# A change to a kernel

A Trainium2 kernel in Tile. Each change is traced through the code before it is run; then its result is given, and at the end why.

## The inputs

From the reference program:

~~~python
D_MODEL = 1024
BATCH = 1
SEQ = 512
DEPTH = 2
GRID_W = 64
CTX_LEN = 256
N_MIXERS = 2
N_MLA = (DEPTH + 1) // 2
N_HYENA = DEPTH // 2
MLA_HEADS = 16
QK_NOPE = 64
QK_ROPE = 32
QK_DIM = QK_NOPE + QK_ROPE
V_HEAD = 64
Q_LORA = 512
KV_LORA = 256
ROPE_THETA = 10000.0
Q_BLOCK = 128
HY_BANDS = 16
HY_POS_DIM = 1 + 2 * HY_BANDS
HY_FILTER_HIDDEN = 64
HY_DECAY_SLOW = math.log(100.0) / 1.5
HY_DECAY_FAST = math.log(100.0) / 0.3
HY_FILTER_INIT = 0.02
D_FF = 2816
EPS = 1e-6
F32 = jnp.float32
kernel_name = 'hybrid_mla_hyena_prefix_dit'
~~~

The reference program's inputs, by name, type and shape:

~~~text
x: float32 [1, 512, 1024]
c: float32 [1, 1024]
ctx: float32 [1, 256, 1024]
c_ctx: float32 [1024]
mod_w: float32 [2, 1024, 6144]
mod_b: float32 [2, 6144]
norm_mix_g: float32 [2, 1024]
norm_ffn_g: float32 [2, 1024]
mla_w_dq: float32 [1, 1024, 512]
mla_g_q: float32 [1, 512]
mla_w_uq: float32 [1, 512, 1536]
mla_w_dkv: float32 [1, 1024, 288]
mla_g_kv: float32 [1, 256]
mla_w_uk: float32 [1, 256, 1024]
mla_w_uv: float32 [1, 256, 1024]
mla_w_o: float32 [1, 1024, 1024]
hy_w_in: float32 [1, 1024, 3072]
hy_b_in: float32 [1, 3072]
hy_conv_w: float32 [1, 3, 3072]
hy_conv_b: float32 [1, 3072]
hy_f_w1: float32 [1, 33, 64]
hy_f_b1: float32 [1, 64]
hy_f_freq1: float32 [1, 64]
hy_f_w2: float32 [1, 64, 64]
hy_f_b2: float32 [1, 64]
hy_f_freq2: float32 [1, 64]
hy_f_w3: float32 [1, 64, 2048]
hy_decay: float32 [1, 1024]
hy_d_bias: float32 [1, 1024]
hy_w_out: float32 [1, 1024, 1024]
hy_b_out: float32 [1, 1024]
ffn_w_up: float32 [2, 1024, 5632]
ffn_conv_w: float32 [2, 3, 5632]
ffn_conv_b: float32 [2, 5632]
ffn_w_down: float32 [2, 2816, 1024]
final_g: float32 [1024]
~~~

## The kernel

This version passes the check below. Parts that the changes do not touch are left out, as marked.

~~~python
import math
from contextlib import ExitStack
import concourse.bass as bass
import concourse.tile as tile
from concourse import mybir
from concourse._compat import with_exitstack
F32 = mybir.dt.float32
F32R = mybir.dt.float32r
I32 = mybir.dt.int32
AF = mybir.ActivationFunctionType
ALU = mybir.AluOpType
AX = mybir.AxisListType
PSUM = bass.MemoryType.PSUM
DRAM = bass.MemoryType.DRAM
P = 128
D = 1024
NC = D // P
T = 512
TC = 256
TK = T + TC
HEADS = 16
DFF = 2816
NE = 2
HK = 6
NFF = DFF // P
NFH = NFF // 2
EPS = 1e-6
ATT_SCALE = 1.0 / math.sqrt(96.0)
VEC = [
    ("c", 8), ("cctx", 8), ("modb0", 48), ("modb1", 48),
    ("gmix0", 8), ("gmix1", 8), ("gffn0", 8), ("gffn1", 8),
    ("gq", 4), ("gkv", 2),
# ... lines 33 to 37 left out
VOFF = {}
_o = 0
for _n, _w in VEC:
    VOFF[_n] = (_o, _w)
    _o += _w
NV = _o
CST = [("ident", 128), ("perm", 128), ("tneg", 4), ("sgn", 1)]
COFF = {}
_o = 0
for _n, _w in CST:
    COFF[_n] = (_o, _w)
    _o += _w
NCST = _o
@with_exitstack
def hybrid_kernel(ctx, tc, A, out):
    nc = tc.nc
    dma = nc.sync.dma_start
    act = nc.scalar.activation
    stt = nc.vector.scalar_tensor_tensor
    vtt = nc.vector.tensor_tensor
    vts = nc.vector.tensor_scalar
    lane = {"after": None, "since": None}
    def mm(*args, **kw):
        i = nc.tensor.matmul(*args, **kw)
        in_order(lane["after"], i)
        if lane["since"] is not None:
            lane["since"].append(i)
        return i
    gp = ctx.enter_context(tc.tile_pool(name="gp", bufs=1, side="right"))
    wp = ctx.enter_context(tc.tile_pool(name="wp", bufs=2, side="right"))
    hp = ctx.enter_context(tc.tile_pool(name="hp", bufs=1, side="left"))
    dr = ctx.enter_context(tc.tile_pool(name="dr", bufs=1, space=DRAM))
    psum = [None, 0, 0]
    def in_order(prev, cur):
        if prev is not None:
            info = mybir.DependencyInfo(mybir.DependencyClass.NoSync, mybir.DependencyReason.DATA)
            tc.add_manual_dep(cur.ins, prev.ins.name, info, reason="issue order")
        return cur
    def pst(name):
        return psum[0].tile([P, 512], F32, tag="ps", name=name, bufs=psum[1])
    def pso(name):
        return psum[0].tile([P, 512], F32, tag="o", name=name, bufs=psum[2])
    def psum_pool(stack, name, n, o=2):
        psum[:] = [stack.enter_context(tc.tile_pool(name=name, bufs=1, space=PSUM, reuse_waits="tile")), n, o]
    vec = gp.tile([P, NV], F32, name="vec")
    cst = gp.tile([P, NCST], F32, name="cst")
    dma(out=cst, in_=A["cst"])
    dma(out=vec, in_=A["vec"])
    def V(name, a=0, b=None):
        o, w = VOFF[name]
        return vec[:, o + a:o + (w if b is None else b)]
    def K(name):
        o, w = COFF[name]
        return cst[:, o:o + w]
    ident = K("ident")
    ident_r = gp.tile([P, P], F32R, name="ident_r")
    perm_r = gp.tile([P, P], F32R, name="perm_r")
    nc.vector.tensor_copy(out=ident_r, in_=ident)
    nc.vector.tensor_copy(out=perm_r, in_=K("perm"))
    ones = gp.tile([P, P], F32, name="ones")
    nc.gpsimd.memset(ones, 1.0)
    modc = gp.tile([P, 2, 48, 2], F32, name="modc")
    gsc = gp.tile([P, 5, 8], F32, name="gsc")
    hcc = gp.tile([P, 3, 24], F32, name="hcc")
    sc = gp.tile([P, 8, 32], F32, name="sc")
    nc.gpsimd.memset(sc, 0.0)
    act(out=sc[:, :, 0], in_=V("c"), func=AF.Silu)
    act(out=sc[:, :, 1], in_=V("cctx"), func=AF.Silu)
    fspec = dr.tile([4, 2, P, 2, 2, 256], F32, name="fspec")
    xspill = dr.tile([P, NC, T], F32, name="xspill")
    hpar = {}
    hi_of = lambda t, out: nc.scalar.copy(out=out, in_=t)
    def split_w(src, n):
        wr = wp.tile([P, 2048], F32, tag="wr", name="wr", bufs=3)
        dma(out=wr[:, :n], in_=src)
        wh = wp.tile([P, 2048], F32R, tag="wh", name="wh", bufs=2)
        wl = wp.tile([P, 2048], F32R, tag="wl", name="wl", bufs=2)
        for a in range(0, n, 1024):
            c = slice(a, min(a + 1024, n))
            nc.scalar.copy(out=wh[:, c], in_=wr[:, c])
            vtt(out=wl[:, c], in0=wr[:, c], in1=wh[:, c], op=ALU.subtract)
        return wh, wl
    def wcols(w, kc, cols):
        return w[:, :kc * cols].rearrange("p (k m) -> p k m", m=cols)
    def mm3(ps, ah, al, bh, bl, first, last):
        mm(ps, lhsT=ah, rhs=bh, start=first, stop=False)
        mm(ps, lhsT=ah, rhs=bl, start=False, stop=False)
        return mm(ps, lhsT=al, rhs=bh, start=False, stop=last)
    def gemm(jobs, rh, rl, nk, parts=(slice(None),), halfway=None):
        for i, c in enumerate(parts):
            for group in (jobs,) if i == 0 else (jobs[:2], jobs[2:]):
                for k in range(nk):
                    for ps, wh, wl, c0 in group:
                        m = mm3(ps[:, c], wh[:, k, c0:c0 + P], wl[:, k, c0:c0 + P], rh(k)[:, c], rl(k)[:, c],
                                k == 0, k == nk - 1)
                    if halfway and k == nk // 2 - 1:
                        halfway(m)
    class Mods:
        def __init__(self, groups):
            self.todo = [(l, u, n, k) for l, u, n in groups for k in range(NC)]
            self.due = self.gate = self.ready = None
            self.age = 0
        def load(self, k0, pool, tag, bufs):
            l, u, n, k = k0
            w = pool.tile([P, 2048], F32, tag=tag, name="mw", bufs=bufs)[:, :n * 1024]
            dma(out=w, in_=A["modw"][l, k * P:(k + 1) * P, u * 1024:(u + n) * 1024])
            return w
        def rows(self, lhsT, w, n, first, last):
            if first:
                self.p = psum[0].tile([P, 512], F32, tag="m", name="modp", bufs=1)
            c = n * 256
            for g in range(4):
                in_order(self.gate, mm(self.p[32 * g:32 * g + 32, :c], lhsT=lhsT, rhs=w[:, g * c:(g + 1) * c], start=first, stop=last))
        def columns(self, l, u, n, ns, pool):
            nj = 2 * n
            ev = pool.tile([P, 512], F32, tag="sq", name="ev", bufs=2)[:, :nj * P]
            nc.scalar.copy(out=ev, in_=self.p[:, :nj * P])
            q = pst("modq")[:, :nj * P]
            for j in range(nj):
                nc.tensor.transpose(out=q[:, j * P:(j + 1) * P], in_=ev[:, j * P:(j + 1) * P], identity=ident)
            c0, c1 = u * 8, (u + n) * 8
            mb = V(f"modb{l}", c0, c1).rearrange("p (g j o) -> p g j o", j=nj, o=1)
            qv = q.rearrange("p (j g r) -> p g j r", j=nj, g=4)[:, :, :, 0:ns]
            mo = modc[:, l, c0:c1, 0:ns].rearrange("p (g j) s -> p g j s", j=nj)
            vtt(out=mo, in0=qv, in1=mb.broadcast_to([P, 4, nj, ns]), op=ALU.add)
        def step_pe(self, n, ws, pool, ahead=0):
            for _ in range(min(n, len(self.todo))):
                l, u, n, k = self.todo.pop(0)
                self.rows(sc[:, k, :], ws.pop(0), n, k == 0, k == NC - 1)
                if k == NC - 1:
                    self.columns(l, u, n, 2, pool)
                if ahead and len(self.todo) >= ahead:
                    ws.append(self.load(self.todo[ahead - 1], pool, "mw", ahead))
        def flush(self):
            self.finish()
            if self.due:
                acc, *group = self.due
                self.due = None
                self.rows(ones[:, 0:32], acc, group[2], True, True)
                self.ready = group
        def finish(self):
            if self.ready:
                l, u, n, pool = self.ready
                self.ready = None
                self.columns(l, u, n, 1, pool)
        def step(self, n, pool, bufs, after):
            self.age += 1
            self.finish()
            if self.age > 1:
                self.flush()
            for _ in range(min(n, len(self.todo))):
                k0 = self.todo.pop(0)
                l, u, n, k = k0
                w = self.load(k0, pool, "mw", bufs)
                if k == 0:
                    self.acc = pool.tile([P, 2048], F32, tag="macc", name="macc", bufs=2)[:, :n * 1024]
                    i = vts(out=self.acc, in0=w, scalar1=sc[:, k, 0:1], scalar2=None, op0=ALU.mult)
                else:
                    i = stt(out=self.acc, in0=w, scalar=sc[:, k, 0:1], in1=self.acc, op0=ALU.mult, op1=ALU.add)
                in_order(after, i)
                if k == NC - 1:
                    self.due = (self.acc, l, u, n, pool)
                    self.age = 0
    def mcol(l, which, j, s=0):
        return modc[:, l, which * 8 + j, s:s + 1]
    def make_gs(slot, l, which, gname, s=0):
        stt(out=gsc[:, slot, :], in0=modc[:, l, which * 8:which * 8 + 8, s], scalar=1.0, in1=V(gname),
            op0=ALU.add, op1=ALU.mult)
    class Norm:
        def __init__(self, n, nt, dim, tmp, halves=1):
            self.n, self.nt, self.dim, self.tmp = n, nt, dim, tmp
            self.nh, self.nth = halves, nt // halves
            self.j = [0] * halves
            self.last = [None] * halves
            self.due, self.n_add = [], 0
            self.cols = [pso("cols") for _ in range(halves)]
        def flush(self, lag=0):
            while self.due and self.due[0][0] <= self.n_add - lag:
                self.colsum(*self.due.pop(0)[1:])
        def colsum(self, src, h, first, last):
            for t in range(self.nth):
                m = mm(self.cols[h][:, t:t + 1], lhsT=src[:, t * P:(t + 1) * P], rhs=ones[:, 0:1],
                       start=first and t == 0, stop=last and t == self.nth - 1)
                self.last[h] = in_order(self.last[h], m)
        def add(self, xj, h=None):
            self.n_add += 1
            self.flush(self.nh)
            n, w = self.n, self.nth * P
            hs = list(range(self.nh)) if h is None else [h]
            j = self.j[hs[0]]
            for i in hs:
                self.j[i] += 1
            if j == 0 and n > 2:
                self.acc = self.tmp.tile([P, self.nt * P], F32, tag="sqa", name="sqa", bufs=1)
                act(out=self.acc, in_=xj, func=AF.Square)
                return
            sq = self.tmp.tile([P, self.nt * P], F32, tag="sq", name="sq", bufs=2)[:, :w * len(hs)]
            if j < n - 1 and n > 2:
                act(out=sq, in_=xj, func=AF.Square)
                acc = self.acc[:, hs[0] * w:hs[-1] * w + w]
                nc.gpsimd.tensor_tensor(out=acc, in0=acc, in1=sq, op=ALU.add)
                if j == n - 2:
                    for i in hs:
                        self.due.append((self.n_add, self.acc[:, i * w:(i + 1) * w], i, True, False))
                return
            vtt(out=sq, in0=xj, in1=xj, op=ALU.mult)
            for i, q in enumerate(hs):
                self.due.append((self.n_add, sq[:, i * w:(i + 1) * w], q, j == 0, j == n - 1))
        def finish(self, bc, h=0, after=None, mm_after=None):
            if mm_after is not None:
                self.last = [mm_after] * self.nh
            self.flush()
            nt, tmp = self.nth, self.tmp
            v = tmp.tile([P, 3, 8], F32, tag="rsq", name="rsq", bufs=2)
            vv, y, t_ = v[:, 0, :nt], v[:, 1, :nt], v[:, 2, :nt]
            in_order(after, vts(out=vv, in0=self.cols[h][:, :nt], scalar1=1.0 / self.dim, scalar2=EPS, op0=ALU.mult,
                                op1=ALU.add))
            vts(out=y.bitcast(I32), in0=vv.bitcast(I32), scalar1=-0.5, scalar2=float(0x5F3759DF), op0=ALU.mult,
                op1=ALU.add)
            for _ in range(3):
                stt(out=t_, in0=y, scalar=-0.5, in1=y, op0=ALU.mult, op1=ALU.mult)
                vtt(out=t_, in0=t_, in1=vv, op=ALU.mult)
                stt(out=y, in0=t_, scalar=1.5, in1=y, op0=ALU.add, op1=ALU.mult)
            dg = tmp.tile([P, self.nt * P], F32, tag="sq", name="dg", bufs=2)
            for t in range(nt):
                vts(out=dg[:, t * P:(t + 1) * P], in0=ident, scalar1=y[:, t:t + 1], scalar2=None, op0=ALU.mult)
            n = nt * P // len(bc)
            for i, b in enumerate(bc):
                in_order(mm_after, mm(b, lhsT=ones, rhs=dg[:, i * n:(i + 1) * n], start=True, stop=True))
    def rstd_bc(chunks, nt, dim, tmp, bc, after=None):
        nm = Norm(len(chunks), nt, dim, tmp)
        for xj in chunks:
            nm.add(xj)
        nm.finish(bc, 0, after)
    def modulated(xj, gs, bc, sh, hi, lo, tmp, n):
        t = tmp.tile([P, n], F32, tag="hx", name="hx", bufs=2)
        stt(out=t, in0=xj, scalar=gs, in1=bc, op0=ALU.mult, op1=ALU.mult)
        act(out=hi, in_=t, func=AF.Identity, bias=sh, scale=1.0)
        return stt(out=lo, in0=t, scalar=sh, in1=hi, op0=ALU.add, op1=ALU.subtract)
    def scaled(xj, g, bc, hi, lo, tmp, n):
        t = tmp.tile([P, n], F32, tag="hx", name="hx", bufs=2)
        stt(out=t, in0=xj, scalar=g, in1=bc, op0=ALU.mult, op1=ALU.mult)
        nc.scalar.copy(out=hi, in_=t)
        vtt(out=lo, in0=t, in1=hi, op=ALU.subtract)
    def conv3(p, z, w0, w1, w2, b):
        act(out=z, in_=p, func=AF.Identity, bias=b, scale=w1)
        stt(out=z[:, 1:T], in0=p[:, 0:T - 1], scalar=w0, in1=z[:, 1:T], op0=ALU.mult, op1=ALU.add)
        stt(out=z[:, 0:T - 1], in0=p[:, 1:T], scalar=w2, in1=z[:, 0:T - 1], op0=ALU.mult, op1=ALU.add)
    def new_h(name):
        hh = hp.tile([P, NC, T], F32R, tag="hh", name=name + "h")
        hl = hp.tile([P, NC, T], F32R, tag="hl", name=name + "l")
        return hh, hl
    TH = (slice(0, T // 2), slice(T // 2, T))
    class ToH:
        def __init__(self, x, nm, slot, l, shw, tmp, name):
            self.x, self.nm, self.tmp, self.name = x, nm, tmp, name
            self.slot, self.l, self.shw = slot, l, shw
            self.cuts = TH if nm.nh == 2 else (slice(0, T),)
            self.n = T // nm.nh
            self.bc = []
        def prep(self, mm_after=None):
            i = len(self.bc)
            self.bc.append(pso("bc")[:, :self.n])
            self.nm.finish([self.bc[i]], i, None, mm_after)
        def run(self):
            while len(self.bc) < len(self.cuts):
                self.prep()
            hh, hl = new_h(self.name)
            for i, c in enumerate(self.cuts):
                for j in range(NC):
                    self.end = modulated(self.x[:, j, c], gsc[:, self.slot, j:j + 1], self.bc[i], mcol(self.l, self.shw, j),
                              hh[:, j, c], hl[:, j, c], self.tmp, self.n)
            return hh, hl
    def sin_of(ps, b, f, pool, outt, n):
        a = pool.tile([P, T], F32, tag="ff", name="sa", bufs=2)[:, :n]
        r = pool.tile([P, T], F32, tag="ff", name="sn", bufs=2)[:, :n]
# ... lines 314 to 317 left out
        vts(out=a, in0=ps, scalar1=b, scalar2=f, op0=ALU.add, op1=ALU.mult)
        vts(out=r, in0=a, scalar1=1.0 / (2 * math.pi), scalar2=big, op0=ALU.mult, op1=ALU.add)
        vts(out=r, in0=r, scalar1=big, scalar2=None, op0=ALU.subtract)
# ... lines 321 to 323 left out
    def load_dft(pool, src, shape, tag, bufs, name, sub=vtt):
        raw = pool.tile([P] + shape, F32, tag=tag, name="dftraw", bufs=bufs)
        dma(out=raw, in_=src)
        hi = pool.tile([P] + shape, F32R, name=name + "h")
        lo = pool.tile([P] + shape, F32R, name=name + "l")
        nc.scalar.copy(out=hi, in_=raw)
        sub(out=lo, in0=raw, in1=hi, op=ALU.subtract)
        return hi, lo
    def filter_phase(early, between, mods):
        with tc.tile_pool(name="fp", bufs=1, side="left", reuse_waits="tile") as fp:
            zt = fp.tile([33, T], F32, tag="win", name="zt", bufs=2)
            w1 = fp.tile([33, 64], F32, name="w1")
            w2 = fp.tile([P, P], F32, name="w2")
            w3 = wp.tile([P, D], F32, tag="wr", name="w3", bufs=3)
            w3h = fp.tile([P, D], F32R, name="w3h")
            w3l = fp.tile([P, D], F32R, name="w3l")
            db = fp.tile([P, D], F32, name="db")
            dec = fp.tile([P, D], F32, name="dec")
# ... lines 342 to 347 left out
            H = T // 2
# ... lines 349 to 351 left out
            h1 = fp.tile([P, H], F32, tag="win", name="h1", bufs=2)
            sin_of(p1, V("fb1"), V("ff1"), fp, h1, H)
            h2 = fp.tile([P, T], F32, tag="fee", name="h2", bufs=1)
            hs = [[fp.tile([P, T], F32R, name=f"hs{a}{b}") for b in range(2)] for a in range(2)]
# ... lines 356 to 370 left out
            ME = load_dft(fp, A["dft"][:, 0:4], [4, P], "fs", 3, "dfte", nc.gpsimd.tensor_tensor)
            MO = [load_dft(fp, A["odft"][ci], [2, 2, P], "fs", 3, f"dfto{ci}", nc.gpsimd.tensor_tensor) for ci in range(2)]
# ... lines 373 to 375 left out
            for hf in range(2):
# ... lines 377 to 379 left out
                for t in range(4):
                    win = fp.tile([P, 512], F32, tag="win", name="win", bufs=2)
                    act(out=win, in_=dec[:, cs], func=AF.Exp, scale=K("tneg")[:, t:t + 1])
                    for a in range(2):
# ... lines 384 to 386 left out
                        f = fp.tile([P, 512], F32, tag="ff", name="ff", bufs=2)
                        vtt(out=f, in0=ps, in1=win, op=ALU.mult)
                        nc.scalar.copy(out=pq[a][0][:, t, :], in_=f)
                        (vtt if a else nc.gpsimd.tensor_tensor)(out=pq[a][1][:, t, :], in0=f, in1=pq[a][0][:, t, :],
                                                            op=ALU.subtract)
                    between()
                for ci in range(2):
                    pa, pb = pst("fa"), pst("fb")
                    for i, ps in enumerate((pa, pb)):
                        mm3(ps, ME[0][:, 2 * i + ci, :], ME[1][:, 2 * i + ci, :], pq[ci][0][:, 2 * i, :],
                            pq[ci][1][:, 2 * i, :], True, True)
                    e = fp.tile([P, 512], F32, tag="fee", name="fee", bufs=1)
                    if ci == 0:
                        stt(out=e, in0=pa, scalar=1.0 / 512, in1=db[:, cs], op0=ALU.mult, op1=ALU.add)
                    else:
                        act(out=e, in_=pa, func=AF.Copy, scale=1.0 / 512)
                    ev = [fp.tile([P, 512], F32, tag=f"fev{kt}", name="fev", bufs=1) for kt in range(2)]
                    stt(out=ev[0], in0=pb, scalar=1.0 / 512, in1=e, op0=ALU.mult, op1=ALU.add)
                    stt(out=ev[1], in0=pb, scalar=(2 * ci - 1) / 512, in1=e, op0=ALU.mult,
                        op1=ALU.subtract if ci else ALU.add)
                    between()
                    for kt in range(2):
# ... lines 409 to 412 left out
                        fs = fp.tile([P, 2, 512], F32, tag="fs", name="fs", bufs=3)
                        for si in range(2):
                            stt(out=fs[:, si, :], in0=po, scalar=(1 - 2 * si) / 512, in1=ev[kt], op0=ALU.mult, op1=ALU.add)
                        for qh in range(2):
                            dma(out=fspec[2 * hf + qh, kt][:, :, ci, :], in_=fs[:, :, qh * 256:qh * 256 + 256])
                        if kt:
                            between()
    vst = [dr.tile([4, P, 6, P], F32, name=f"vst{i}") for i in range(2)]
    rst = [[dr.tile([2, T], F32, name=f"rst{a}{p}") for p in range(HEADS // 2)] for a in range(2)]
    def mla():
        L = {}
        with ExitStack() as st:
            a1 = st.enter_context(tc.tile_pool(name="a1", bufs=1, side="left"))
            x = a1.tile([P, NC, T], F32, tag="x", name="x")
            xc = a1.tile([P, NC, TC], F32, tag="xc", name="xc")
            psum_pool(st, "pa", 5)
            mods = Mods([(0, 0, 2), (0, 2, 2)])
            slots = [(wp, "wh", 2), (wp, "wh", 2), (wp, "wl", 2), (wp, "wl", 2), (a1, "mw", 2), (a1, "mw", 2),
                     (wp, "wr", 3), (wp, "wr", 3)]
            ws = []
            def early():
                ws.extend(mods.load(mods.todo[k], *slots[k]) for k in range(NE))
            def ahead():
                ws.extend(mods.load(mods.todo[k], a1, "mw", 2) for k in range(2))
            def first_loads():
                ws.extend(mods.load(mods.todo[k], *slots[k]) for k in range(NE, 4))
                for i in range(4):
                    dma(out=x[:, 2 * i:2 * i + 2, :], in_=A["x"][:, 2 * i:2 * i + 2, :])
                ws.extend(mods.load(mods.todo[k], *slots[k]) for k in range(4, 8))
                dma(out=xc, in_=A["ctx"])
            nm = Norm(NC, 4, D, a1)
            hooks, started, wk = [], [], []
            L["wdkv"] = wk
            def between():
                if not started:
                    started.append(True)
                    first_loads()
                    step = lambda: mods.step_pe(1, ws, a1)
                    add = lambda j: (lambda: nm.add(x[:, j, :]))
                    hooks.extend([()] * 2 + [(step, add(0), add(1))] + [(step, add(j)) for j in range(2, 8)] + [(step, ahead)])
                    hooks[HK] += (lambda: wk.append(split_w(A["wdkv0"], 2048)),)
                    hooks[7] += (lambda: wk.append(split_w(A["wdkv1"], 1024)),)
                elif hooks:
                    for f in hooks.pop(0):
                        f()
            filter_phase(early, between, mods)
            while hooks:
                between()
            at = atx.enter_context(tc.tile_pool(name="at", bufs=1, side="right", reuse_waits="tile"))
            L["at"] = at
            L["cos"] = at.tile([P, T], F32, name="cosq")
            L["sin"] = at.tile([P, T], F32, name="sinq")
            L["ckh"] = at.tile([P, 2, TK], F32R, name="ckh")
            L["ckl"] = at.tile([P, 2, TK], F32R, name="ckl")
            L["kb"] = [(at.tile([P, TK], F32R, name=f"kh{i}"), at.tile([P, TK], F32R, name=f"kl{i}")) for i in range(2)]
            dma(out=L["cos"], in_=A["rope"][0])
            dma(out=L["sin"], in_=A["rope"][1])
            with tc.tile_pool(name="a2", bufs=1, side="left", reuse_waits="tile") as a2:
                latents(lambda n: mods.step_pe(n, ws, a1, 2), nm, a1, a1, a2, x, xc, L)
        with ExitStack() as st:
            ab = st.enter_context(tc.tile_pool(name="ab", bufs=1, side="left", reuse_waits="tile"))
            psum_pool(st, "pb", 7, 1)
            return attention(ab, L)
    def latents(step, nm, nrm, a1, a2, x, xc, L):
        at, cosq, sinq, ckh, ckl = (L[n] for n in ("at", "cos", "sin", "ckh", "ckl"))
# ... lines 478 to 484 left out
        ch, cl = (a2.tile([P, NC, TC], F32R, tag=n, name=n) for n in ("ch", "cl"))
        for j in range(NC):
            modulated(xc[:, j, :], gsc[:, 1, j:j + 1], bcc[:, :TC], mcol(0, 0, j, 1), ch[:, j, :], cl[:, j, :], a2, TC)
        ckv = a1.tile([P, 2, TK], F32, tag="xc", name="ckv")
        both = a1.tile([P, NC, T], F32, tag="x", name="cq")
        cq, kpe = both[:, 0:4, :], both[:, 4:6, :].rearrange("p a b -> p (a b)")[:, :TK]
        wk = [(wcols(w[0], 8, c), wcols(w[1], 8, c)) for w, c in zip(L["wdkv"], (256, 128))]
        for rh, rl, n, o in ((hh, hl, T, TC), (ch, cl, TC, 0)):
# ... lines 493 to 497 left out
            if o:
                t1 = a2.tile([P, T], F32, tag="hx", name="kt1", bufs=2)
                vtt(out=t1[64:96], in0=pss[2][64:96, :], in1=cosq[64:96], op=ALU.mult)
                vtt(out=kpe[64:96, TC:], in0=pss[2][96:128, :], in1=sinq[96:128], op=ALU.mult)
                vtt(out=kpe[64:96, TC:], in0=kpe[64:96, TC:], in1=t1[64:96], op=ALU.add)
            else:
                nc.scalar.copy(out=kpe[64:96, :TC], in_=pss[2][64:96, :n])
            step(2)
        nk = Norm(2, 6, 256, nrm)
        def norm_kv(m):
            bk = [pst(f"bk{i}")[:, :384] for i in range(2)]
            nk.finish(bk, 0, None, m)
            for j in range(2):
                for i in range(2):
                    c = slice(384 * i, 384 * i + 384)
                    scaled(ckv[:, j, c], V("gkv", j, j + 1), bk[i], ckh[:, j, c], ckl[:, j, c], a2, 384)
        for b in range(2):
# ... lines 515 to 517 left out
            gemm([(pss[0], *w, 0), (pss[1], *w, P)], lambda k: hh[:, k, :], lambda k: hl[:, k, :], 8,
                 halfway=norm_kv if b else None)
            for i in range(2):
                nc.scalar.copy(out=cq[:, 2 * b + i, :], in_=pss[i])
            if b == 0:
                for j in range(2):
                    nk.add(ckv[:, j, :])
            step(2)
        L["wuk"] = split_w(A["wuk"], 2048)
        wr = wp.tile([P, 2048], F32, tag="wr", name="wr", bufs=3)
        dma(out=wr, in_=A["wuv"])
        wr = wcols(wr, 2, 1024)
        u0 = [wcols(a2.tile([P, 2048], F32R, tag=t, name="wuv"), 2, 512) for t in ("ch", "cl")]
        u1 = [[at.tile([P, T], F32R, tag="wv", name="wuv", bufs=4) for k in range(2)] for _ in range(2)]
        uv = ([u0[0][:, k, :] for k in range(2)], [u0[1][:, k, :] for k in range(2)]), u1
        for hf in range(2):
            for k in range(2):
                c = slice(hf * 512, hf * 512 + 512)
                nc.scalar.copy(out=uv[hf][0][k], in_=wr[:, k, c])
                vtt(out=uv[hf][1][k], in0=wr[:, k, c], in1=uv[hf][0][k], op=ALU.subtract)
        def prod_v(hf, t):
            ts_ = slice(t * P, t * P + P)
            pv = pst("pv")
            for k in range(2):
                mm3(pv, ckh[:, k, ts_], ckl[:, k, ts_], uv[hf][0][k], uv[hf][1][k], k == 0, k == 1)
            sb = at.tile([P, T], F32, tag="vsb", name="vsb", bufs=2)
            nc.scalar.copy(out=sb, in_=pv)
            dma(out=vst[hf][:, :, t, :].rearrange("q p d -> p q d"), in_=sb.rearrange("p (q d) -> p q d", q=4))
# ... lines 546 to 548 left out
        L["cqh"], L["cql"] = (wp.tile([P, 4, T], F32R, tag="wr", name=n, bufs=3) for n in ("cqh", "cql"))
        nq = Norm(4, 4, 512, nrm)
        for j in range(4):
            nq.add(cq[:, j, :])
        kb = L["kb"]
        kh, kl = kb[0]
        nc.scalar.copy(out=kh[64:96], in_=kpe[64:96])
        nc.gpsimd.tensor_tensor(out=kl[64:96], in0=kpe[64:96], in1=kh[64:96], op=ALU.subtract)
        nc.gpsimd.tensor_copy(out=kh[96:97], in_=ones[96:97, 0:1].broadcast_to([1, TK]))
        same_rope(kb, 1)
        for t in range(6):
            if t < 2:
                prod_k(0, t, kb, L)
            if t == 3:
                nq.finish([bq])
            prod_v(0, t)
        prod_v(1, 0)
        for j in range(4):
            scaled(cq[:, j, :], V("gq", j, j + 1), bq, L["cqh"][:, j, :], L["cql"][:, j, :], a2, T)
    def same_rope(kb, i):
        for a, n in ((0, 97), (1, 96)):
            dma(out=kb[i][a][64:n].bitcast(F32), in_=kb[0][a][64:n].bitcast(F32))
    def split_ps(src, hi, lo, sub=vtt):
        nc.scalar.copy(out=hi, in_=src)
        sub(out=lo, in0=src, in1=hi, op=ALU.subtract)
    def prod_k(p, i, kb, L):
        ckh, ckl = L["ckh"], L["ckl"]
        wh, wl = (wcols(w, 2, 1024) for w in L["wuk"])
        cs, ks = slice(p * P, p * P + P), slice(i * 384, i * 384 + 384)
        pk = pst("pk")[:, :384]
        for k in range(2):
            mm3(pk, wh[:, k, cs], wl[:, k, cs], ckh[:, k, ks], ckl[:, k, ks], k == 0, k == 1)
        for b in range(2):
            kh, kl = kb[(2 * p + b) % 4]
            split_ps(pk[64 * b:64 * b + 64], kh[0:64, ks], kl[0:64, ks])
    def attention(ab, L):
        at, cosq, sinq, cqh, cql = (L[n] for n in ("at", "cos", "sin", "cqh", "cql"))
        kb = L["kb"] + [(ab.tile([P, TK], F32R, name=f"kh{i}"), ab.tile([P, TK], F32R, name=f"kl{i}")) for i in (2, 3)]
        qb = [(ab.tile([P, T], F32R, name=f"qh{i}"), ab.tile([P, T], F32R, name=f"ql{i}")) for i in range(4)]
        wq = {0: tuple(wcols(w, 4, 384) for w in L["wuq"])}
        def load_wq(g):
            w = split_w(A["wuq"][g], 1536)
            wq[g] = (wcols(w[0], 4, 384), wcols(w[1], 4, 384))
# ... lines 592 to 595 left out
        def load_v(p):
            vf[p] = ab.tile([P, 6, 2, 64], F32, tag="vf", name="vf", bufs=2)
            dma(out=vf[p].rearrange("p k b d -> p k (b d)"), in_=vst[p // 4][p % 4])
        def gemm_q(g, r):
            pe = pst("pq")
            gemm([(pe, *wq[g], r * P)], lambda k: cqh[:, k, :], lambda k: cql[:, k, :], 4)
            return pe
        rope = {}
        def rope_in(g):
            pe = gemm_q(g, 0)
            ph = ab.tile([P, T], F32R, tag="ph", name="rph", bufs=1)
            pl = ab.tile([P, T], F32R, tag="pl", name="rpl", bufs=1)
            split_ps(pe, ph, pl)
            sb = ab.tile([P, T], F32, tag="ou", name="rsb", bufs=2)
            vtt(out=sb, in0=pe, in1=cosq, op=ALU.mult)
            return ph, pl, sb
        def rope_out(g, ph, pl, sb):
# ... lines 613 to 615 left out
            qt = ab.tile([P, T], F32, tag="rb", name="rqt", bufs=1)
# ... lines 617 to 621 left out
            rope[g] = [at.tile([P, T], F32R, tag="rope", name="rope", bufs=2) for _ in range(2)]
# ... lines 623 to 626 left out
        def put_rope(p):
            for a in range(2):
                for b in range(2):
                    i = 2 * (p % 2) + b
                    dma(out=qb[(2 * p + b) % 4][a][64:96].bitcast(F32),
                        in_=rope[p // 2][a][32 * i:32 * i + 32].bitcast(F32))
        def prod_q(p):
            pe = gemm_q(p // 2, 1 + p % 2)
            for b in range(2):
                qh, ql = qb[(2 * p + b) % 4]
                split_ps(pe[64 * b:64 * b + 64], qh[0:64], ql[0:64])
        mxs, m2s = {}, {}
        def max_step(h, qt):
            kh, _ = kb[h % 4]
            qh, _ = qb[h % 4]
            if qt == 0:
                m2s[h] = ab.tile([P, 4, 2], F32, tag="m2", name="m2", bufs=2)
            for i in range(2):
                sm = pst("sm")[:, :384]
                mm(sm, lhsT=qh[0:96, qt * P:(qt + 1) * P], rhs=kh[0:96, i * 384:(i + 1) * 384], start=True, stop=True)
                nc.vector.reduce_max(out=m2s[h][:, qt, i:i + 1], in_=sm, axis=AX.X)
            if qt == 3:
                mxs[h] = ab.tile([P, 4], F32R, tag="mx", name="mx", bufs=2)
                vtt(out=mxs[h], in0=m2s[h][:, :, 0], in1=m2s[h][:, :, 1], op=ALU.max)
        def max_row(h):
            mr = pst("mr")
            for qt in range(4):
                mm(mr[0:1, qt * P:(qt + 1) * P], lhsT=mxs[h][:, qt:qt + 1], rhs=ident_r, start=True, stop=True)
            act(out=qb[h % 4][0][96:97], in_=mr[0:1, :], func=AF.Copy, scale=-1.0)
        pts, accs = {}, {}
        def s_step(h, kt):
# ... lines 658 to 664 left out
            pf = ab.tile([P, T], F32, tag="pf", name="pf", bufs=11)
# ... lines 666 to 669 left out
            if kt == 1:
                accs[h] = at.tile([P, T], F32, tag="wv", name="acc", bufs=4)
# ... lines 672 to 678 left out
        def value_block(p, kts, sums=None):
# ... lines 680 to 696 left out
            if kts and kts[-1] == 5:
                ous[p] = ab.tile([P, T], F32, tag="ou", name="ou", bufs=2)
                nc.scalar.copy(out=ous[p], in_=pos.pop(p))
            if sums is not None:
                p = sums
                sm = ab.tile([P, T], F32, tag="sm", name="sm", bufs=1)
# ... lines 703 to 705 left out
                rs = ab.tile([16, 64], F32, tag="rs", name="rs", bufs=1)
# ... lines 707 to 709 left out
                rb = ab.tile([P, T], F32, tag="rb", name="rb", bufs=1)
# ... lines 711 to 713 left out
        def normalize():
            while norm:
                p, ou, rb = norm.pop(0)
                vtt(out=ou, in0=ou, in1=rb, op=ALU.mult)
                nc.scalar.copy(out=oh[:, p, :], in_=ou)
                vtt(out=ol[:, p, :], in0=ou, in1=oh[:, p, :], op=ALU.subtract)
        NP = HEADS // 2
        load_v(0)
        first = rope_in(0)
# ... lines 723 to 726 left out
        for h in range(2):
            m2 = ab.tile([P, 4, 2], F32, tag="m2", name="m2", bufs=2)
            mxs[h] = ab.tile([P, 4], F32R, tag="mx", name="mx", bufs=2)
# ... lines 730 to 811 left out
    def ffn(x, l, hh, hl, fp, nm, mid, extra):
        def up(jj, w):
            pss = [pst("ua"), pst("ug")]
            return [(pss[0], *w, 0), (pss[1], *w, P)]
        def post(jj, pss):
            zs = []
            for i, p in enumerate(pss):
                z = fp.tile([P, T], F32, tag=f"z{i}", name=f"z{i}", bufs=2)
# ... lines 820 to 822 left out
            sg = fp.tile([P, T], F32, tag="sg", name="sg", bufs=2)
            act(out=sg, in_=zs[1], func=AF.Silu)
            vtt(out=sg, in0=sg, in1=zs[0], op=ALU.mult)
            gh = fp.tile([P, T], F32R, tag="gh", name="gh", bufs=NFH)
            gl = fp.tile([P, T], F32R, tag="gl", name="gl", bufs=NFH)
# ... lines 828 to 861 left out
    def hyena(hh, hl):
        with tc.tile_pool(name="hy", bufs=1, side="left", reuse_waits="tile") as hy:
            yf = hy.tile([P, NC, T], F32, name="yf")
            M = {}
# ... lines 866 to 872 left out
            def zconv(p, c, tag, bufs):
                z = hy.tile([P, T], F32, tag=tag, name=tag, bufs=bufs)
                conv3(p, z, V("hcw0", c, c + 1), V("hcw1", c, c + 1), V("hcw2", c, c + 1), wsum[:, c:c + 1])
                vtt(out=z[:, 0:1], in0=z[:, 0:1], in1=e0[:, c:c + 1], op=ALU.add)
                vtt(out=z[:, T - 1:T], in0=z[:, T - 1:T], in1=e2[:, c:c + 1], op=ALU.add)
                return z
            def quarter(qi):
                fq = hy.tile([P, 2, 2, 2, 256], F32, tag="fq", name="fq", bufs=1)
                for kt in range(2):
                    dma(out=fq[:, kt], in_=fspec[qi, kt])
                uh = hy.tile([P, 4, 256], F32R, tag="uh", name="uh")
                ul = hy.tile([P, 4, 256], F32R, tag="ul", name="ul")
                x1 = []
                pss = {}
                def in_gemm(bs, parts):
                    jobs = []
                    for b in bs:
                        w = split_w(A["win"][3 * qi + b], 2048)
                        w = (wcols(w[0], 8, 256), wcols(w[1], 8, 256))
                        pss[b] = [pst("hz0"), pst("hz1")]
                        jobs += [(pss[b][0], *w, 0), (pss[b][1], *w, P)]
                    gemm(jobs, lambda k: hh[:, k, :], lambda k: hl[:, k, :], 8, parts)
# ... lines 895 to 897 left out
                def conv(b):
                    if b == 2:
                        x1.extend(zconv(pss[b][i], 2 * qi + i, "x1", 4) for i in range(2))
                        return
                    c = 2 * qi + b
                    z2 = zconv(pss[b][0], 8 + c, "z2", 2)
                    zv = zconv(pss[b][1], 16 + c, "zv", 2)
                    us[b] = hy.tile([P, 4, P], F32, tag="u", name="u", bufs=1)
                    vtt(out=us[b], in0=dv4(z2), in1=dv4(zv), op=ALU.mult)
                def turn(b):
                    pt = pso("pt")
                    uf = us[b].rearrange("p a b -> p (a b)")
                    for t in range(4):
                        nc.tensor.transpose(out=pt[:, t * P:(t + 1) * P], in_=uf[:, t * P:(t + 1) * P], identity=ident)
                    ptv = pt.rearrange("p (t d) -> p t d", t=4)
                    cs = slice(b * P, b * P + P)
                    nc.scalar.copy(out=uh[:, :, cs], in_=ptv)
                    vtt(out=ul[:, :, cs], in0=ptv, in1=uh[:, :, cs], op=ALU.subtract)
# ... lines 916 to 933 left out
                IM = (M["ce"], M["se"]), (M["co"], M["so"])
                zz = {}
                for nm in ("eh", "el", "oh", "ol"):
                    zz[nm] = hy.tile([P, 2, 2, 256], F32R, tag="zz" + nm, name="zz" + nm)
                two = lambda t: t.rearrange("p (a b) -> p a b", a=2)
                eo = []
                for o in range(2):
# ... lines 941 to 945 left out
                    e = hy.tile([P, 2, 256], F32, tag="se", name="se", bufs=1)
                    nc.scalar.copy(out=e, in_=pa)
                    s0 = hy.tile([P, 2, 256], F32, tag=f"eo0{o}", name="eo0", bufs=1)
                    s1 = hy.tile([P, 2, 256], F32, tag=f"eo1{o}", name="eo1", bufs=1)
# ... lines 950 to 957 left out
                for kt in range(2):
                    zs = []
                    for si, op in enumerate((ALU.add, ALU.subtract)):
                        s = eo[1][kt] if si else hy.tile([P, 2, 256], F32, tag="s0", name="s0", bufs=1)
                        vtt(out=s, in0=eo[0][kt], in1=eo[1][kt], op=op)
                        f = fq[:, kt, si]
                        m1 = hy.tile([P, 2, 256], F32, tag="m1", name="m1", bufs=1)
                        vtt(out=m1, in0=s, in1=f, op=ALU.mult)
                        z = hy.tile([P, 2, 256], F32, tag=f"zs{si}", name=f"zs{si}", bufs=1)
                        vtt(out=z[:, 0], in0=m1[:, 0], in1=m1[:, 1], op=ALU.subtract)
                        m2 = hy.tile([P, 2, 256], F32, tag="m2", name="m2", bufs=1)
# ... lines 969 to 972 left out
                    for nm, op in (("e", ALU.add), ("o", ALU.subtract)):
                        s = hy.tile([P, 2, 256], F32, tag="s0", name="se", bufs=1) if nm == "e" else zs[1]
# ... lines 975 to 977 left out
                for i in range(2):
                    yield
                    ds_ = slice(i * P, i * P + P)
                    py = pso("py")
                    for pi, nm in enumerate(("e", "o")):
                        n = 0
                        for kt in range(2):
# ... lines 985 to 992 left out
            def split_y(js):
                for j in js:
                    nc.scalar.copy(out=yh[:, j, :], in_=yf[:, j, :])
                    vtt(out=yl[:, j, :], in0=yf[:, j, :], in1=yh[:, j, :], op=ALU.subtract)
# ... lines 997 to 1012 left out
    psum_pool(ctx, "pc", 5)
    with tc.tile_pool(name="f0", bufs=1, side="left", reuse_waits="tile") as fp:
        x = fp.tile([P, NC, T], F32, name="x0")
        dma(out=x, in_=A["x"])
        mods = Mods([(0, 4, 1)])
        th = ToH(x, Norm(NC, 4, D, fp, 2), 2, 0, 3, fp, "hf0")
        project(x, oh, ol, "wo", 0, th.nm, lambda m: (mods.finish(), th.prep(m)), lambda i: mods.step(4, fp, 2, i) if mods.todo else mods.flush())
        mods.finish()
        make_gs(2, 0, 4, "gffn0")
# ... lines 1022 to 1024 left out
        ffn(x, 0, hh, hl, fp, th.nm, th.prep, lambda i, n: mods.step(n, fp, 2, i))
        mods.flush()
        mods.finish()
        for i in range(4):
# ... lines 1029 to 1032 left out
    yh, yl = hyena(hh, hl)
    with tc.tile_pool(name="f1", bufs=1, side="left", reuse_waits="tile") as fp:
        x = fp.tile([P, NC, T], F32, name="x1")
        for i in range(4):
            dma(out=x[:, 2 * i:2 * i + 2, :], in_=xspill[:, 2 * i:2 * i + 2, :])
        th = ToH(x, Norm(NC, 4, D, fp, 2), 3, 1, 3, fp, "hf1")
        project(x, yh, yl, "wout", 1, th.nm, th.prep, lambda i: None, "hbout")
        hh, hl = th.run()
        th = ToH(x, Norm(NC, 4, D, fp, 2), None, None, None, fp, None)
        def finish(m=None):
            th.prep(m)
            c = TH[len(th.bc) - 1]
            for j in range(NC):
                stt(out=x[:, j, c], in0=x[:, j, c], scalar=V("gfin", j, j + 1), in1=th.bc[-1], op0=ALU.mult, op1=ALU.mult)
                if j % 2:
                    dma(out=out[:, j - 1:j + 1, c], in_=x[:, j - 1:j + 1, c])
        ffn(x, 1, hh, hl, fp, th.nm, finish, lambda i, n: None)
        finish()
def _consts():
    import numpy as np
    f32 = np.float32
    cst = np.zeros((P, NCST), f32)
    def put(name, a):
        o, w = COFF[name]
        cst[:, o:o + w] = a
    put("ident", np.eye(P, dtype=f32))
    perm = np.zeros((P, P), f32)
    for m in range(P):
        b, r = m // 8, m % 8
        perm[(b ^ 1) * 8 + r, m] = 1.0
    put("perm", perm)
    order = np.concatenate([np.arange(c, T, 4) for c in range(4)])
    t = np.linspace(0.0, 1.0, T, dtype=f32)
    put("tneg", -t[order].reshape(4, P).T)
    put("sgn", np.where(np.arange(P) < 64, 1.0, -1.0).astype(f32)[:, None])
    w = (f32(2.0 * math.pi) * np.arange(T, dtype=f32) / f32(T)).astype(f32)
    f = np.linspace(1e-4, 15, 16, dtype=f32)
# ... lines 1070 to 1075 left out
    col = np.tile(np.arange(64, dtype=f32), T // 64)
# ... lines 1077 to 1079 left out
    rope = np.stack([np.tile(np.cos(ang).T, (4, 1)), np.tile((np.sin(ang) * sg).T, (4, 1))]).astype(f32)
# ... lines 1081 to 1089 left out
def _pack(i):
    import numpy as np
    def cols(v):
        return v.reshape(-1, P).T
    def tile_w(w, m):
        k = w.shape[0] // P
        return w.reshape(k, P, w.shape[1] // m, m).transpose(2, 1, 0, 3).reshape(-1, P, k * m)
    def dup(v):
        return np.concatenate([v, v]).reshape(P, 1)
# ... lines 1099 to 1141 left out
    r["fw2"] = np.tile(i["hy_f_w2"][0], (2, 2))
# ... lines 1143 to 1147 left out
def kernel(**inputs):
# ... lines 1149 to 1155 left out
    A = {
        name[3:]: nc.dram_tensor(name, a.shape, mybir.dt.from_np(a.dtype), kind="ExternalInput").ap()
        for name, a in arrays.items()
    }
    out = nc.dram_tensor("out_x", (P, NC, T), F32, kind="ExternalOutput").ap()
# ... lines 1161 to 1166 left out
~~~

## The check

Each version is built for the chip and then run in the instruction-level simulator with its race detector on. The run must end, and the outputs must be finite and agree with the reference within bounds. A version can fail by a data race, a semaphore race, a deadlock, NaN or inf, wrong values, a read of memory that it has not written, or a refusal by the build. The simulator fills memory that was never written with NaN and refuses most reads of bytes that still belong to an earlier tile. Tile gives a tile its slot at its first write; tiles of one tag take their slots in the order in which the code first writes them, while other ready work may be reordered; a deadlock over slots is found when the kernel is built.

## Change 1, to the kernel above

~~~diff
--- before.py
+++ after.py
@@ -41,13 +41,14 @@
     VOFF[_n] = (_o, _w)
     _o += _w
 NV = _o
-CST = [("ident", 128), ("perm", 128), ("tneg", 4), ("sgn", 1)]
+CST = [("ident", 128), ("tneg", 4), ("sgn", 1), ("perm", 128)]
 COFF = {}
 _o = 0
 for _n, _w in CST:
     COFF[_n] = (_o, _w)
     _o += _w
 NCST = _o
+NCP = COFF["perm"][0]
 @with_exitstack
 def hybrid_kernel(ctx, tc, A, out):
     nc = tc.nc
@@ -80,8 +81,8 @@
     def psum_pool(stack, name, n, o=2):
         psum[:] = [stack.enter_context(tc.tile_pool(name=name, bufs=1, space=PSUM, reuse_waits="tile")), n, o]
     vec = gp.tile([P, NV], F32, name="vec")
-    cst = gp.tile([P, NCST], F32, name="cst")
-    dma(out=cst, in_=A["cst"])
+    cst = gp.tile([P, NCP], F32, name="cst")
+    dma(out=cst, in_=A["cst"][:, :NCP])
     dma(out=vec, in_=A["vec"])
     def V(name, a=0, b=None):
         o, w = VOFF[name]
@@ -93,16 +94,18 @@
     ident_r = gp.tile([P, P], F32R, name="ident_r")
     perm_r = gp.tile([P, P], F32R, name="perm_r")
     nc.vector.tensor_copy(out=ident_r, in_=ident)
-    nc.vector.tensor_copy(out=perm_r, in_=K("perm"))
-    ones = gp.tile([P, P], F32, name="ones")
+    ones = gp.tile([P, 64], F32, name="ones")
     nc.gpsimd.memset(ones, 1.0)
+    pick = {}
+    def make_pick(pool):
+        t = pick[0] = pool.tile([P, 4, P], F32, name="pick")
+        nc.gpsimd.memset(t, 0.0)
+        for g in range(4):
+            nc.gpsimd.memset(t[32 * g:32 * g + 1, g, :], 1.0)
     modc = gp.tile([P, 2, 48, 2], F32, name="modc")
     gsc = gp.tile([P, 5, 8], F32, name="gsc")
     hcc = gp.tile([P, 3, 24], F32, name="hcc")
-    sc = gp.tile([P, 8, 32], F32, name="sc")
-    nc.gpsimd.memset(sc, 0.0)
-    act(out=sc[:, :, 0], in_=V("c"), func=AF.Silu)
-    act(out=sc[:, :, 1], in_=V("cctx"), func=AF.Silu)
+    sc = gp.tile([P, 8], F32, name="sc")
     fspec = dr.tile([4, 2, P, 2, 2, 256], F32, name="fspec")
     xspill = dr.tile([P, NC, T], F32, name="xspill")
     hpar = {}
@@ -163,7 +166,7 @@
         def step_pe(self, n, ws, pool, ahead=0):
             for _ in range(min(n, len(self.todo))):
                 l, u, n, k = self.todo.pop(0)
-                self.rows(sc[:, k, :], ws.pop(0), n, k == 0, k == NC - 1)
+                self.rows(pick[1][:, k, :], ws.pop(0), n, k == 0, k == NC - 1)
                 if k == NC - 1:
                     self.columns(l, u, n, 2, pool)
                 if ahead and len(self.todo) >= ahead:
@@ -191,9 +194,9 @@
                 w = self.load(k0, pool, "mw", bufs)
                 if k == 0:
                     self.acc = pool.tile([P, 2048], F32, tag="macc", name="macc", bufs=2)[:, :n * 1024]
-                    i = vts(out=self.acc, in0=w, scalar1=sc[:, k, 0:1], scalar2=None, op0=ALU.mult)
+                    i = vts(out=self.acc, in0=w, scalar1=sc[:, k:k + 1], scalar2=None, op0=ALU.mult)
                 else:
-                    i = stt(out=self.acc, in0=w, scalar=sc[:, k, 0:1], in1=self.acc, op0=ALU.mult, op1=ALU.add)
+                    i = stt(out=self.acc, in0=w, scalar=sc[:, k:k + 1], in1=self.acc, op0=ALU.mult, op1=ALU.add)
                 in_order(after, i)
                 if k == NC - 1:
                     self.due = (self.acc, l, u, n, pool)
@@ -211,13 +214,17 @@
             self.last = [None] * halves
             self.due, self.n_add = [], 0
             self.cols = [pso("cols") for _ in range(halves)]
+        def square(self, name):
+            return self.tmp.tile([P, min(self.nt, 4) * P], F32, tag="sq", name=name, bufs=2)
         def flush(self, lag=0):
             while self.due and self.due[0][0] <= self.n_add - lag:
                 self.colsum(*self.due.pop(0)[1:])
         def colsum(self, src, h, first, last):
-            for t in range(self.nth):
-                m = mm(self.cols[h][:, t:t + 1], lhsT=src[:, t * P:(t + 1) * P], rhs=ones[:, 0:1],
-                       start=first and t == 0, stop=last and t == self.nth - 1)
+            w = self.nth * 32
+            for g in range(4):
+                q = src[g // 2][:, g % 2 * w:(g % 2 + 1) * w] if isinstance(src, list) else src[:, g * w:(g + 1) * w]
+                m = mm(self.cols[h][32 * g:32 * g + 32, :w], lhsT=ones[:, 0:32], rhs=q,
+                       start=first, stop=last)
                 self.last[h] = in_order(self.last[h], m)
         def add(self, xj, h=None):
             self.n_add += 1
@@ -231,7 +238,15 @@
                 self.acc = self.tmp.tile([P, self.nt * P], F32, tag="sqa", name="sqa", bufs=1)
                 act(out=self.acc, in_=xj, func=AF.Square)
                 return
-            sq = self.tmp.tile([P, self.nt * P], F32, tag="sq", name="sq", bufs=2)[:, :w * len(hs)]
+            if self.nt > 4:
+                w = self.nt * 64
+                sqs = [self.square("sq")[:, :w] for _ in range(2)]
+                for i, t in enumerate(sqs):
+                    c = slice(i * w, i * w + w)
+                    vtt(out=t, in0=xj[:, c], in1=xj[:, c], op=ALU.mult)
+                self.due.append((self.n_add, sqs, 0, j == 0, j == n - 1))
+                return
+            sq = self.square("sq")[:, :w * len(hs)]
             if j < n - 1 and n > 2:
                 act(out=sq, in_=xj, func=AF.Square)
                 acc = self.acc[:, hs[0] * w:hs[-1] * w + w]
@@ -247,10 +262,11 @@
             if mm_after is not None:
                 self.last = [mm_after] * self.nh
             self.flush()
-            nt, tmp = self.nth, self.tmp
-            v = tmp.tile([P, 3, 8], F32, tag="rsq", name="rsq", bufs=2)
-            vv, y, t_ = v[:, 0, :nt], v[:, 1, :nt], v[:, 2, :nt]
-            in_order(after, vts(out=vv, in0=self.cols[h][:, :nt], scalar1=1.0 / self.dim, scalar2=EPS, op0=ALU.mult,
+            w = self.nth * 32
+            v = self.square("rsq")
+            vv, y = v[:, :w], v[:, w:2 * w]
+            t_ = v[:, 2 * w:3 * w] if w <= P else self.square("rsq2")[:, :w]
+            in_order(after, vts(out=vv, in0=self.cols[h][:, :w], scalar1=1.0 / self.dim, scalar2=EPS, op0=ALU.mult,
                                 op1=ALU.add))
             vts(out=y.bitcast(I32), in0=vv.bitcast(I32), scalar1=-0.5, scalar2=float(0x5F3759DF), op0=ALU.mult,
                 op1=ALU.add)
@@ -258,12 +274,10 @@
                 stt(out=t_, in0=y, scalar=-0.5, in1=y, op0=ALU.mult, op1=ALU.mult)
                 vtt(out=t_, in0=t_, in1=vv, op=ALU.mult)
                 stt(out=y, in0=t_, scalar=1.5, in1=y, op0=ALU.add, op1=ALU.mult)
-            dg = tmp.tile([P, self.nt * P], F32, tag="sq", name="dg", bufs=2)
-            for t in range(nt):
-                vts(out=dg[:, t * P:(t + 1) * P], in0=ident, scalar1=y[:, t:t + 1], scalar2=None, op0=ALU.mult)
-            n = nt * P // len(bc)
-            for i, b in enumerate(bc):
-                in_order(mm_after, mm(b, lhsT=ones, rhs=dg[:, i * n:(i + 1) * n], start=True, stop=True))
+            n = 4 // len(bc)
+            for g in range(4):
+                b = bc[g // n][:, (g % n) * w:(g % n + 1) * w]
+                in_order(mm_after, mm(b, lhsT=pick[0][:, g, :], rhs=y, start=True, stop=True))
     def rstd_bc(chunks, nt, dim, tmp, bc, after=None):
         nm = Norm(len(chunks), nt, dim, tmp)
         for xj in chunks:
@@ -425,6 +439,12 @@
             a1 = st.enter_context(tc.tile_pool(name="a1", bufs=1, side="left"))
             x = a1.tile([P, NC, T], F32, tag="x", name="x")
             xc = a1.tile([P, NC, TC], F32, tag="xc", name="xc")
+            s2 = pick[1] = a1.tile([P, 8, 32], F32, name="s2")
+            nc.gpsimd.memset(s2, 0.0)
+            act(out=s2[:, :, 0], in_=V("c"), func=AF.Silu)
+            act(out=s2[:, :, 1], in_=V("cctx"), func=AF.Silu)
+            nc.gpsimd.tensor_copy(out=sc, in_=s2[:, :, 0])
+            make_pick(a1)
             psum_pool(st, "pa", 5)
             mods = Mods([(0, 0, 2), (0, 2, 2)])
             slots = [(wp, "wh", 2), (wp, "wh", 2), (wp, "wl", 2), (wp, "wl", 2), (a1, "mw", 2), (a1, "mw", 2),
@@ -440,6 +460,9 @@
                     dma(out=x[:, 2 * i:2 * i + 2, :], in_=A["x"][:, 2 * i:2 * i + 2, :])
                 ws.extend(mods.load(mods.todo[k], *slots[k]) for k in range(4, 8))
                 dma(out=xc, in_=A["ctx"])
+                perm = a1.tile([P, T], F32, tag="sq", name="perm", bufs=2)[:, :P]
+                dma(out=perm, in_=A["cst"][:, NCP:])
+                nc.gpsimd.tensor_copy(out=perm_r, in_=perm)
             nm = Norm(NC, 4, D, a1)
             hooks, started, wk = [], [], []
             L["wdkv"] = wk
@@ -503,6 +526,7 @@
             else:
                 nc.scalar.copy(out=kpe[64:96, :TC], in_=pss[2][64:96, :n])
             step(2)
+        kb = L["kb"]
         nk = Norm(2, 6, 256, nrm)
         def norm_kv(m):
             bk = [pst(f"bk{i}")[:, :384] for i in range(2)]
@@ -522,6 +546,7 @@
             if b == 0:
                 for j in range(2):
                     nk.add(ckv[:, j, :])
+                nk.flush()
             step(2)
         L["wuk"] = split_w(A["wuk"], 2048)
         wr = wp.tile([P, 2048], F32, tag="wr", name="wr", bufs=3)
@@ -550,7 +575,6 @@
         nq = Norm(4, 4, 512, nrm)
         for j in range(4):
             nq.add(cq[:, j, :])
-        kb = L["kb"]
         kh, kl = kb[0]
         nc.scalar.copy(out=kh[64:96], in_=kpe[64:96])
         nc.gpsimd.tensor_tensor(out=kl[64:96], in0=kpe[64:96], in1=kh[64:96], op=ALU.subtract)
@@ -1013,6 +1037,7 @@
     psum_pool(ctx, "pc", 5)
     with tc.tile_pool(name="f0", bufs=1, side="left", reuse_waits="tile") as fp:
         x = fp.tile([P, NC, T], F32, name="x0")
+        make_pick(fp)
         dma(out=x, in_=A["x"])
         mods = Mods([(0, 4, 1)])
         th = ToH(x, Norm(NC, 4, D, fp, 2), 2, 0, 3, fp, "hf0")
@@ -1033,6 +1058,7 @@
     yh, yl = hyena(hh, hl)
     with tc.tile_pool(name="f1", bufs=1, side="left", reuse_waits="tile") as fp:
         x = fp.tile([P, NC, T], F32, name="x1")
+        make_pick(fp)
         for i in range(4):
             dma(out=x[:, 2 * i:2 * i + 2, :], in_=xspill[:, 2 * i:2 * i + 2, :])
         th = ToH(x, Norm(NC, 4, D, fp, 2), 3, 1, 3, fp, "hf1")
~~~

### Trace

1. The hunks in order.
- CST reordered, NCP = offset of "perm"; `cst` is cut to NCP columns and its DMA to match.
- `ones` [P,128] becomes [P,64]; `make_pick`; `sc` becomes [P,8]; the `perm_r` copy leaves the head.
- `step_pe` reads `pick[1]`, `step` reads `sc[:, k:k+1]`.
- Norm: `square`, `colsum` into four 32-partition strips, a split square for nt=6, `finish` with Newton on [P,w] and `pick` matmuls; tag "rsq" and the tile `dg` are gone.
- mla: `s2`, `sc` copy, `make_pick(a1)`; `perm` through a1's "sq"; `kb` moved; `nk.flush()`.
- `make_pick(fp)` in f0 and f1.

2. Constants. Widths are ident 128, tneg 4, sgn 1, perm 128. Offsets become 0, 128, 132, 133, so NCP=133 and NCST=261. `put` in `_consts` uses `COFF`, so the host array follows. `K("ident")`, `K("tneg")` and `K("sgn")` end at column 133, inside `cst`. `A["cst"][:, NCP:]` is 128 wide and `perm` is sliced to 128. The shapes match.

3. Who writes `perm_r` before its first reader? `first_loads` runs at the first `between()`, inside `filter_phase`, before `latents` and `attention`. There `dma(out=perm...)` is followed by `nc.gpsimd.tensor_copy(out=perm_r, in_=perm)`. GpSimd reads and writes SBUF only, and the F32R output is the kind GpSimd already writes into `kh[96:97]`. No printed reader of `perm_r` comes earlier; the rope lines are left out but lie in later functions.

4. `sc` and `s2`. `s2` is zeroed whole, then columns 0 and 1 are written by Silu. `rows(pick[1][:, k, :]...)` gets [P,32], as the old `sc[:, k, :]` did. `sc` is copied from `s2[:, :, 0]`, [P,8], and `step` takes [P,1] scalars. `step_pe` is used only from mla, while a1 lives: two groups of 8 trips, with the closure passed to `latents` inside a1. After a1 only `step`, `flush` and `finish` appear in printed lines, and these read `sc` and `ones[:, 0:32]`. Both are in gp.

5. `ones` at 64 columns. Printed uses take `0:32` and `[96:97, 0:1]`; the old `lhsT=ones` full-width use has gone. Uses in `s_step` and `value_block` are left out, so nothing is claimed for them.

6. colsum, nt=4, one half: nth=4, w=128. g=0 reads src columns 0:128 into partitions 0:32, and g=3 reads 384:512 into 96:128. With halves=2, nth=2 and w=64, src is 256 wide and g=3 reads 192:256. With nt=6, w=192; `src[g // 2]` is 384 wide and g=3 reads list item 1 at 192:384, tokens 576:768. For nt=2, w=64 covers 256. Every token is summed once.

7. Does `start=first` on four matmuls in one bank wipe sums? The Trainium skill's PSUM page says that `first_mm` clears the bank only on the quadrants written. Each strip is one quadrant, and start is now given for each g, where the old code gave it only at t=0. In the first add all four start; in the last none does, and the chain through `self.last[h]` keeps PE order. If start were given on g=0 only, stale bits would matter; it is not. The sums accumulate properly.

8. Is a 32-column stationary with output at 32g legal? K=128, M=32, start partitions 0, 32, 64, 96: `mods.rows` with `ones[:, 0:32]` has the same form, and the TensorE page gives the output start partition as the column tile. Different column tiles may write one bank together. Legal.

9. finish. All 128 partitions of `cols[h][:, :w]` were written, 32 equal rows per strip, so y is finite everywhere. `pick[0][:, g, :]` is 1 in row 32g and zero elsewhere, so each output row is `y[32g, :]`, tokens g*w onward. For len(bc)=1, n=4 and b is `bc[0]` at g*w; w=128 fills 512 and w=64 fills 256. For bk, n=2: g=2 goes to `bk[1]` columns 0:192 and g=3 to 192:384. Zero times finite adds nothing. The starts that share a bank are on disjoint columns with no later accumulation, so cleared bits do no harm.

10. Scratch widths. nt=4: `v` is 512 wide and 3*128=384 fits. nt=2: 256 wide, 3*64=192 fits. nt=6: 512 wide, 2*192=384 fits, and `w <= P` is false, so `rsq2` supplies t_. The halves case uses 192 of 512.

11. Can "sq", bufs 2, deadlock? nk: add 1 takes both slots. Add 2 starts with `self.flush(self.nh)`: due[0][0]=1 <= 2-1, so the readers of add 1 are issued before the next two tiles are written. Add 2 again holds both slots, and `step(2)` follows and may call `columns`, which needs an `ev` tile of the same tag. Would it wait on colsums issued only at halfway? The new `nk.flush()` issues them before `step(2)`. That line closes it.

12. At halfway, `rsq` and `rsq2` need both slots. Earlier tiles end in colsums already issued, or in transposes of `ev` issued before the b=1 gemm. The bc matmuls follow m on PE, and m does not depend on them. After them both slots free, and the `ev` of the last `columns` comes after the whole gemm. No cycle.

13. Other norms: `finish` flushes all dues before taking `v`, so `v` holds one slot as `dg` did. A pending `sq` of `nm` together with an `ev` or a `v` of another norm makes two. `perm` is released by its copy, whose operands need no later work. In f0, `v` is held through Newton, but its last readers are the matmuls placed after `mm_after`, where the readers of `dg` stood.

14. Lifetime of `pick[0]`. mla norms use a1's tile, including `norm_kv` and nq in `latents`; f0 and f1 replace the entry before their `Norm` and `ToH`. The printed attention part forms no Norm. GpSimd's zero memset and one memsets overlap in the same partitions, and Tile orders them and the PE readers. Start partitions are multiples of 32.

15. Space. gp loses 256 (`ones`), 512 (`cst`) and 992 (`sc`) = 1760 bytes per partition. a1 gains 2048+1024 and loses 2*(3072-2048)=2048 in "sq" and 192 in "rsq": 3072-2240-1760 = -928. f0 and f1 gain 2048-192-1760 = +96 bytes at most. Growth is tiny, but f0 is a full phase (`gh`, `gl`, `mw`, `macc`, wp and hp are large); the total cannot be formed, since `project` and part of VEC are left out. A small risk stays.

16. Hazards between engines: DVE reads `cols` after all four strips by tracked dependence, and `cols` and `bc` are separate bank tiles. Nothing unordered appears.

17. Weighing: the riskiest new access is the pair of two-slot `sqs` lists in nk, closed by the lagged flush in `add` and by `nk.flush()` before `step(2)`. The strip layout and the `pick` broadcast agree for all four shapes. Left over are 96 bytes in f0 and f1 and unseen users of `ones`. The forecast is a pass.

Verdict before the run: it passes the check (chance of passing: 80 in 100).

### Result

The version passed the check. It also gave the right result on a Trainium2 chip.

## Why change 1 passed

A near version deadlocked:

~~~text
DeadlockException: Deadlock detected!
Tile ev_1049 (needed by I-1050, InstTensorCopy from kernel.py::157) is waiting for a slot of tag 'sq' of pool 'a1' (bufs=2); all of that tag's slots are held by sq_1037, sq_1038.
Tile wh_1182 (needed by I-1184, InstTensorCopy from kernel.py::120) is waiting for a slot of tag 'wh' (without tag= or offset=, a tile's tag is its name) of pool 'wp' (bufs=2); all of that tag's slots are held by wh_1059, wh_1158.
If the tiles on a line above must be live at the same time, raise bufs= for their tag or give some of them another tag.
  line 1186, in kernel: with tile.TileContext(nc) as tc:
~~~

From that version to this one:

~~~diff
--- before.py
+++ after.py
@@ -547,4 +547,5 @@
                 for j in range(2):
                     nk.add(ckv[:, j, :])
+                nk.flush()
             step(2)
         L["wuk"] = split_w(A["wuk"], 2048)
~~~

The tightest place is tag "sq" of pool a1, which has two slots. For `nk` (nt=6) each `add` takes both of them as `sqs`. The second `add` frees the first pair through `self.flush(self.nh)`, but its own pair stays in `due`. `step(2)` follows, and when it completes a group, `columns` writes `ev`, a third "sq" tile.

`nk.flush()` emits the column sums of the second pair before `step(2)`, so their last readers come before `ev` in the code and both slots come free.

Without that line the sums wait for `nk.finish(bk, 0, None, m)`. There `self.last = [mm_after] * self.nh` puts them behind `m`, a matmul halfway through the b=1 gemm. The near version's message names exactly this tag: `ev_1049` waits while `sq_1037` and `sq_1038` hold both slots. These are likely the second pair. `ev` waits for the sums that would free them, and those sums sit behind `m`. The b=1 gemm likely waits in turn for `ev`: its PSUM tiles share tag "ps" with `modq`, which comes earlier in the code and is first written by transposes of `ev`. The line on `wh_1182` is likely the same jam seen from the weight loads.

The deciding rule comes from the check's slot order and the message: with all slots held, the readers that free at least one of them must be emitted without needing the tile that waits.

The trace in hindsight. The forecast was right. Step 11 decided it: it named the `ev` tile, the two held slots and the closing `nk.flush()`, which is the fault in the near version's message. One clause of step 12 is false: that the `ev` of the last `columns` comes after the whole gemm. The near version's `ev_1049` waits on column sums that are emitted halfway through the b=1 gemm, so it belongs to the `step(2)` after b=0. The printed hooks run eight trips and so finish the first of the two groups, so this `ev` is the last one. The conclusion of step 12, no cycle, still holds, since `nk.flush()` lets that `ev` be written and read before the gemm. Recounted: step 10's 384, 192 and 384 columns fit 512, 256 and 512; step 15's -928 and +96 bytes agree.

The printed calls of `step(2)` alone do not show which trip completes a group, since lines of `latents` are left out; step 11 rightly said "may call", and the message points to the trip after b=0. Steps 5 and 14 left unseen users of `ones` and unseen parts of `attention` open, and step 15 left the space total open. The passing build and chip run settle these for this version.

To carry over. When a change makes one operation hold every slot of a shared tag and its readers are deferred, check that they are emitted before the next tile of that tag is written, above all when the deferral ties them behind a later matmul.
